# A change to a kernel

A Trainium2 kernel in raw Bass. Each change is traced through the code before it is run; then its result is given, and at the end why.

## The inputs

From the reference program:

~~~python
D_MODEL = 2048
BATCH = 1
SEQ = 256
DEPTH = 1
DEC_BATCH = 8
DEC_SEQ = 4
PAST_LEN = 1024
PAGE_SIZE = 128
A_HEADS = 8
A_DQK = 128
A_DV = 256
A_QK_W = A_HEADS * A_DQK
A_V_W = A_HEADS * A_DV
A_CHUNK = 64
GATE_CAP = 15.0
B_HEADS = 16
B_Q_LORA = 512
B_KV_LORA = 512
B_NOPE = 128
B_ROPE = 64
B_QK = B_NOPE + B_ROPE
B_V = 128
ROPE_THETA = 10000.0
Q_BLOCK = 128
ATTN_SCALE = B_QK ** -0.5
D_FF = 5632
CONV_W = 3
EPS = 1e-6
IN_SPLITS = (A_QK_W, A_QK_W, A_V_W, A_V_W, A_HEADS, A_HEADS, B_Q_LORA, B_KV_LORA, B_ROPE, D_MODEL, D_MODEL)
D_IN = sum(IN_SPLITS)
kernel_name = 'hybrid_mlstm_mla_convffn_step'
~~~

The reference program's inputs, by name, type and shape:

~~~text
x_prompt: float32 [1, 256, 2048]
x_sample: float32 [8, 4, 2048]
cache_kv_latent: float32 [1, 80, 128, 512]
cache_k_rope: float32 [1, 80, 128, 64]
state_mlstm_C: float32 [1, 8, 8, 128, 256]
state_mlstm_n: float32 [1, 8, 8, 128]
state_mlstm_m: float32 [1, 8, 8]
state_conv: float32 [1, 8, 2, 11264]
page_table: int32 [8, 8]
g_attn_norm: float32 [1, 2048]
w_in: float32 [1, 2048, 11344]
b_gates: float32 [1, 16]
g_q_a: float32 [1, 512]
w_uq: float32 [1, 512, 16, 192]
g_qk_nope_q: float32 [1, 128]
g_qk_rope_q: float32 [1, 32]
g_kv_a: float32 [1, 512]
w_uk: float32 [1, 512, 16, 128]
w_uv: float32 [1, 512, 16, 128]
g_qk_nope_k: float32 [1, 128]
g_qk_rope_k: float32 [1, 32]
g_mlstm_out: float32 [1, 2048]
w_branch_a: float32 [1, 2048, 2048]
w_branch_b: float32 [1, 2048, 2048]
w_out: float32 [1, 2048, 2048]
g_ffn_norm: float32 [1, 2048]
w_up: float32 [1, 2048, 11264]
w_conv: float32 [1, 3, 11264]
b_conv: float32 [1, 11264]
w_down: float32 [1, 5632, 2048]
~~~

## The kernel

This version passes the check below. Parts that the changes do not touch are left out, as marked.

~~~python
from contextlib import ExitStack
import math
import numpy as np
import concourse.bass as bass
from concourse import mybir
F32 = mybir.dt.float32
F32R = mybir.dt.float32r
I32 = mybir.dt.int32
ALU = mybir.AluOpType
ACT = mybir.ActivationFunctionType
AX = mybir.AxisListType
P = 128
D = 2048
KC = D // P
S_P, NB, S_S = 256, 8, 4
N_S = NB * S_S
T = S_P + N_S
# ... lines 18 to 22 left out
BH, QL, KVL, NOPE, ROPE, BV = 16, 512, 512, 128, 64, 128
LC = KVL // P
# ... lines 25 to 36 left out
class At:
    def __init__(self, c, step=0, i=None):
        self.c, self.step, self.i = c, step, i
    def __add__(self, k):
        return At(self.c + k, self.step, self.i)
    def __sub__(self, k):
        return self + (-k)
    def of(self, mul=1, add=0):
        if self.i is None:
            return self.c * mul + add
        return self.i * (self.step * mul) + (self.c * mul + add)
    def div(self, n, add=0, mul=1):
        if self.i is None:
            return (self.c // n + add) * mul
        return self.i * (self.step // n * mul) + (self.c // n + add) * mul
    def mod(self, n):
        return self.c % n
def need(eng, sem, value):
    if isinstance(value, int) and value < 1:
        return
    eng.wait_ge(sem, value)
class Own:
    def __init__(self, sem):
        self.sem, self.count = sem, At(0)
# ... lines 61 to 120 left out
    frm, to = row[:, None], row[None, :]
# ... lines 122 to 124 left out
def build(nc, A, O):
    ctx = ExitStack()
    def sb(stack, name, shape, dt=F32):
        return stack.enter_context(nc.sbuf_tensor(name, shape, dt))
    def lasting(name):
        return ctx.enter_context(nc.semaphore(name))
    phase_sems = []
    def sem(name):
        phase_sems.append(nc.alloc_semaphore(name=name))
        return phase_sems[-1]
# ... lines 135 to 144 left out
    hb_dram = nc.dram_tensor("hb_scratch", (P, BH, S_P), F32, kind="Internal").ap()
# ... lines 146 to 149 left out
    with ctx:
# ... lines 151 to 201 left out
        def w_load(sp, n, view, col, width=P, k0=0, kc=KC):
# ... lines 203 to 212 left out
        def split_lo(dve, n, width=P, kc=KC):
# ... lines 214 to 216 left out
            lo = ws["lo"][:, n.mod(2), :].rearrange("p (k m) -> p k m", m=P)[:, 0:kc, 0:width]
            dve.tensor_tensor(lo, a, h.bitcast(F32), ALU.subtract).then_inc(w_lo, 1)
        def block(pe, n, z, xH, xL, width=P, kc=KC, first=True, last=True, ready=None):
# ... lines 220 to 223 left out
            for k in range(kc):
                if ready is not None:
                    ready(k)
                hi = ws["hi"][:, n.mod(2), k * P:k * P + width]
# ... lines 228 to 230 left out
            for k in range(kc):
                lo = ws["lo"][:, n.mod(2), k * P:k * P + width]
# ... lines 233 to 246 left out
        RAW, QD = 4, P // 4
        RC = P + QD
        raw = sb(kept, "raw", [P, RAW, 4 * RC])
        raw_at = nc.sbuf_base - 16 * RAW * RC
        HH = BH * S_S // 2
        BLK, XKEY = 3 * NOPE, 2 * NOPE
        UK_HEADS = ((0, 2), (2, 5), (5, 8))
        UK_RAW = (6144, 0, 3072)
        def uk_width(g):
            return (UK_HEADS[g][1] - UK_HEADS[g][0]) * NOPE
        def uk_raw(g):
# ... lines 258 to 264 stand in the diff
        def uk_difference(g, n):
            if g == 0:
                return uk_x[:, n]
            at = 2 * n + (8 if g == 1 else 0)
            return uk_more_f[:, at * BLK:(at + 2) * BLK].rearrange("p (c w) -> p c w", c=2)
        STAGE = ARENA - 4 * 4 * KC * P
        uk_all = nc.alloc_sbuf_tensor_at("uk_all", [P, 8 * KC * P // 2 + (2 * XB + 2 * WB) // 4], F32R, offset=STAGE)
        AT_X = 4 * KC * P
        AT_Z = AT_X + 28 * (XKEY + 2 * HH)
        AT_END = AT_Z + 20 * BLK
        uk_all_f = nc.alloc_sbuf_tensor_at("uk_all_f", [P, 8 * KC * P // 2 + (2 * XB + 2 * WB) // 4], F32, offset=STAGE)
        B11, B21, B22, T1, T2, T3, T4 = range(7)
        UK_ORDER = (B11, B21, T2, T3, T1, B22, T4)
        A11, A12, S2, S3, S1, S4, A22 = range(7)
        def pair_of_blocks(buf, at, step=1):
            return buf[:, at * BLK:(at + 2 * step) * BLK].rearrange("p (c x w) -> p c x w", c=2, x=step)[:, :, 0, :]
        def uk_op(g, op, part, plain=False):
# ... lines 282 to 287 left out
            if g == 2:
                at = AT_Z + 2 * (op + 7 * part) * BLK
                return whole[:, at:at + 2 * BLK].rearrange("p (c w) -> p c w", c=2)
            if part or op == T4:
                at = 1 if op == T4 else (0, 4, 5)[op]
                return pair_of_blocks(whole, at, 2)
            return pair_of_blocks(whole, 8 + 2 * op)
        def uk_key(g, op, part, plain=False):
            x = uk_op(g, op, part, plain)
            return x[:, :, HH:HH + XKEY] if g == 0 else x
        def uk_source(g, op):
            if op >= T1:
# ... lines 300 to 306 stand in the diff
            return sum(not uk_early(m, y) for m in range(n + 1) for y in range(7 if m < n else x + 1))
        raw_in = [lasting(f"raw_in{s}") for s in range(RAW)]
        lat_v = A["cache_kv_latent"][0]
        kr_v = A["cache_k_rope"][0]
        lat_q = lat_v.rearrange("n (b j) c -> n j b c", j=QD)
        kr_q = kr_v.rearrange("n (b j) c -> n j b c", j=QD)
        uk_q = A["w_uk"][0].rearrange("(q m i) h d -> q i m (h d)", q=4, m=LC)
        def quadrant(g):
            return slice(g * QD, (g + 1) * QD)
        def page_load(sp, b, j, slot, free=None):
            v = sp.value_load(page[0:1, bass.ds(b.of(NPG, j), 1)], min_val=0, max_val=NPOOL - 1)
            if free is not None:
                need(sp, *free)
            dst = raw[:, slot, :].rearrange("p (b c) -> p b c", b=4)
            for g in range(4):
# ... lines 322 to 327 stand in the diff
        uk_v = A["w_uk"][0].rearrange("(k p) h d -> p k (h d)", p=P)
        uv_v = A["w_uv"][0].rearrange("(k p) h d -> p k (h d)", p=P)
        uq_v = A["w_uq"][0].rearrange("(k p) h e -> p k (h e)", p=P)
        nm = {x: lasting("nm_" + x) for x in ("sq", "sum", "rt", "r", "y", "hi", "lo")}
# ... lines 332 to 334 left out
        class Norm:
# ... lines 336 to 341 left out
            def add(self, pe, c):
                pe.wait_ge(nm["sq"], self.c0 + c + 1)
                pe.matmul(self.ps[:, 0:T], ones, self.buf["sq"][:, c % 2, :], start=c == 0,
                          stop=c == self.n - 1).then_inc(nm["sum"], 1)
# ... lines 346 to 348 left out
            def scalar(self, act, ready=lambda c: None):
                for c in range(self.n):
                    ready(c)
                    if c >= 2:
                        act.wait_ge(nm["sum"], self.c0 + c - 1)
                    act.activation(self.buf["sq"][:, c % 2, :], self.src[:, c, :], ACT.Square).then_inc(nm["sq"], 1)
                act.wait_ge(nm["sum"], self.c0 + self.n)
                need(act, nm["y"], self.c0)
                act.activation(self.buf["r"][:], self.ps[:, 0:T], ACT.Sqrt, scale=1.0 / (self.n * P), bias=eps).then_inc(nm["rt"], 1)
                if self.H is not None:
                    for c in range(self.n):
                        act.wait_ge(nm["y"], self.c0 + c + 1)
                        act.activation(self.H[:, c, :], self.buf["y"][:, c % 2, :], ACT.Copy).then_inc(nm["hi"], 1)
            def vector(self, dve):
# ... lines 363 to 365 left out
                for c in range(self.n):
                    if self.H is not None:
                        if c >= 2:
                            dve.wait_ge(nm["lo"], self.lo0() + c - 1)
# ... lines 370 to 380 left out
            def low(self, dve, c):
                dve.wait_ge(nm["hi"], self.h0 + c + 1)
                dve.tensor_tensor(self.L[:, c, :], self.buf["y"][:, c % 2, :], self.H[:, c, :].bitcast(F32), ALU.subtract).then_inc(nm["lo"], 1)
# ... lines 384 to 396 left out
        with ExitStack() as heads:
# ... lines 398 to 449 left out
            ho = u_reg[:, 0].rearrange("p s c -> p (s c)").rearrange("p (s a c) -> p s a c", s=2, a=2)
# ... lines 451 to 462 left out
            x_t, x_one, x_ss, x_add, x_rt, x_rc, x_dg, x_z, x_H, x_L, x_hb = (
                sem("x_" + x) for x in ("t", "one", "ss", "add", "rt", "rc", "dg", "z", "H", "L", "hb"))
# ... lines 465 to 468 left out
            a_sum, a_rt, a_rc, a_n = (sem("a_" + x) for x in ("sum", "rt", "rc", "n"))
# ... lines 470 to 475 left out
            r_t, r_sq, r_sum, r_ss, ct_t, ct_ev = (
                sem("kr_" + x) for x in ("t", "sq", "sum", "ss", "ctt", "ctev"))
            k_mm, k_sq, k_smp, k_sum, k_add, k_rt, k_rc, k_new, k_nadd, k_nrt = (
# ... lines 479 to 485 stand in the diff
            def slot_of(i):
                return (N0 + i) % 4
            def landed(eng, i):
# ... lines 489 to 491 left out
            PAIRS = BH // 2
            def uq_part(which, p):
                return ws[which][:, (p + 1) % 2, 0:LC * GW].rearrange("p (k m) -> p k m", k=LC)
            with nc.Block() as blk:
                @blk.sync
                def _(sp):
# ... lines 498 to 504 left out
                    for name, r in (("g_qk_rope_q", G_RQ), ("g_qk_rope_k", G_RK)):
                        sp.dma_start(rows[r:r + 1, :].rearrange("o (h e) -> o h e", h=4), A[name].unsqueeze(1).broadcast_to([1, 4, P // 4])).then_inc(rows_in, 16)
# ... lines 507 to 564 left out
                    def out(p):
                        sp.wait_ge(e_oev, 2 * p + 2)
                        sp.dma_start(hb_dram[:, 2 * p:2 * p + 2, :], ho[:, p % 2]).then_inc(e_st[p % 2], 16)
                    read(VCH + 1)
                    uk_again(2)
# ... lines 570 to 576 stand in the diff
                            uk_again(0)
                            read(VCH + 3)
                            uk_again(1)
                @blk.tensor
                def _(pe):
# ... lines 582 to 741 left out
                    for h in range(BH + 3):
# ... lines 743 to 747 left out
                        if h == 1:
# ... lines 749 to 752 left out
                            pe.wait_ge(q_smp, 3 * PAIRS)
# ... lines 754 to 763 left out
                        if h == 2:
                            pe.wait_ge(s_ev, 1)
                            pe.wait_ge(q_t2, PAIRS)
# ... lines 767 to 770 left out
                            pe.wait_ge(q_rot, PAIRS)
# ... lines 772 to 812 left out
                    def scores(p):
                        for a in range(2):
# ... lines 815 to 817 left out
                            elif h < 4:
                                pe.wait_ge(k_add, PAIRS)
                                pe.wait_ge(k_nadd, 1)
                            else:
                                pe.wait_ge(e_sc, h - 3)
# ... lines 823 to 840 left out
                    def values(h):
# ... lines 842 to 848 left out
                        pe.matmul(bank[7][:, P:S_P], vv[:, 1, cols], pT[:, h % 2, S_P:], start=False, stop=True).then_inc(e_o, 1)
# ... lines 850 to 871 left out
                def _(act):
# ... lines 873 to 909 left out
                    act.activation(ws["hi"][:, 1, :], stage[:, 3, :], ACT.Copy).then_inc(w_hi, 1)
# ... lines 911 to 1004 left out
                    for h in range(BH):
                        keys(h)
                        if h == 0:
                            act.wait_ge(q_ind, PAIRS)
# ... lines 1009 to 1049 left out
                    def scaled(h):
                        act.wait_ge(e_rc, h + 1)
                        for t, (c0, c1) in enumerate(((0, P), (P, 3 * P))):
                            act.activation(sm[:, h % 4, c0:c1], sm[:, h % 4, c0:c1], ACT.Copy, scale=sums[:, h % 4, t:t + 1]).then_inc(e_nm, 1)
# ... lines 1054 to 1057 left out
                    def out(h):
                        act.wait_ge(e_o, h + 1)
                        need(act, e_st[h // 2 % 2], 16 * (h // 4))
                        act.activation(ho[:, h // 2 % 2, h % 2, :], bank[7][:, 0:S_P], ACT.Copy).then_inc(e_oev, 1)
# ... lines 1062 to 1066 left out
                    scaled(0)
                    scaled(1)
                    values_of(1, 0)
                    values_of(1, 1)
                    for p in range(PAIRS):
# ... lines 1072 to 1082 stand in the diff
                        out(2 * p)
                    out(BH - 1)
                @blk.gpsimd
                def _(pool):
                    pool.wait_ge(w_landed[1], 16)
                    for g in range(4):
                        part = slice(g * 4 * P, (g + 1) * 4 * P)
# ... lines 1090 to 1092 left out
                    for p in range(PAIRS):
# ... lines 1094 to 1099 left out
                    pool.wait_ge(c_done, PAIRS)
# ... lines 1101 to 1103 left out
                    for m, g in enumerate((2, 0, 1)):
# ... lines 1105 to 1108 left out
                        pool.tensor_tensor(t1, b12, b11, ALU.subtract).then_inc(uk_diff, 1)
                        pool.tensor_tensor(t3, b22, b12, ALU.subtract).then_inc(uk_diff, 1)
                        pool.wait_ge(uk_diff, 4 * m + 1)
# ... lines 1112 to 1117 stand in the diff
                    dve.memset(ssx[:], 1.0).then_inc(x_one, 1)
                    for q in (slice(N_S, 2 * N_S), slice(2 * N_S, P)):
                        dve.memset(x_tok[q, 2, :], 0.0).then_inc(x_z, 1)
# ... lines 1121 to 1135 left out
                    for c in range(KC):
                        dve.wait_ge(x_H, c + 1)
                        dve.scalar_tensor_tensor(xnL[:, c, :], bank[4 + c % 4][:, 0:T], vec[:, G_ATTN + c:G_ATTN + c + 1], xnH[:, c, :].bitcast(F32),
                                                 ALU.mult, ALU.subtract).then_inc(x_L, 1)
                    for n in range(3):
                        dve.wait_ge(x_wh[n], 3)
                        dve.wait_ge(w_hi, n + 1)
                        dve.tensor_tensor(first_lo[n], stage[:, n, :], first_hi[n].bitcast(F32), ALU.subtract).then_inc(w_lo, 1)
# ... lines 1144 to 1151 left out
                    def uq_low(p):
# ... lines 1153 to 1158 left out
                        dve.tensor_tensor(l_[:, :, 2 * NOPE:].rearrange("p k (a e) -> p k a e", a=2), w_[:, :, :, NOPE:],
                                          h_[:, :, 2 * NOPE:].rearrange("p k (a e) -> p k a e", a=2).bitcast(F32), ALU.subtract).then_inc(uq_lo, 1)
                    dve.wait_ge(w_done, 2)
                    for n in range(3, 9):
# ... lines 1163 to 1165 left out
                        if n == 7:
                            dve.wait_ge(cq_hi, 1)
                            dve.tensor_tensor(cqL, cqT[:], cqH.bitcast(F32), ALU.subtract).then_inc(cq_lo, 1)
# ... lines 1169 to 1181 left out
                    def key_rope():
# ... lines 1183 to 1187 left out
                        dve.tensor_tensor(krr[:, :, 0:h2], rot[:, 0], rot[:, 1], ALU.subtract).then_inc(kg_r, 1)
# ... lines 1189 to 1215 left out
                    def key_norm(i):
                        dve.wait_ge(k_sum, i + 1)
                        dve.tensor_tensor(rkb[:, 2 * i:2 * i + 2, :], bank[4 + i % 2][:].rearrange("p (a s) -> p a s", a=2),
                                          ssrb[:].unsqueeze(1).broadcast_to([P, 2, S_P]), ALU.add).then_inc(k_add, 1)
# ... lines 1220 to 1223 left out
                    for h in range(BH + 3):
# ... lines 1225 to 1232 left out
                        if h == 6:
                            dve.wait_ge(qd_z, 1)
                            dve.wait_ge(qd_hi, 1)
                            dve.tensor_tensor(qLZ[0:ROPE].rearrange("p b q -> p (b q)"), bank[7][0:ROPE, :],
                                              qHH[0:ROPE].rearrange("p b q -> p (b q)").bitcast(F32), ALU.subtract).then_inc(qd_lo, 1)
# ... lines 1238 to 1252 left out
                    def soft(h):
# ... lines 1254 to 1259 left out
                        dve.scalar_tensor_tensor(s_[:, P:3 * P], b[:, P:3 * P], rq[:, 1, h:h + 1], rkb[:, h, :], ALU.mult, ALU.mult).then_inc(e_sc, 1)
                        dve.wait_ge(e_sc, h + 1)
                        tri_ = s_.rearrange("p (d c) -> p d c", d=3)[:, 0:3:2, :]
# ... lines 1263 to 1268 stand in the diff
                        dve.reciprocal(sums[:, h % 4, :], sums[:, h % 4, :]).then_inc(e_rc, 1)
                    for h in range(2):
                        soft(h)
                    norm_(0)
                    norm_(1)
                    key_inverse(PAIRS - 2)
                    key_inverse(PAIRS - 1)
# ... lines 1276 to 1288 stand in the diff
        recycle()
        def head_load(sp, h, m):
            base, mul = ((O_Q, P), (O_K, P), (O_V, DV), (O_V + P, DV), (O_O, DV), (O_O + P, DV))[m]
            w_load(sp, At(N0 + 6 * h.c + m, 6 * h.step, h.i), w_in_v, h.of(mul, base))
        xn_back, xn_last = lasting("xn_back"), lasting("xn_last")
        nm_made, nm_out = lasting("nm_made"), lasting("nm_out")
        with ExitStack() as ph:
            NJ = NPG + 1
            HQ = BH * S_S
            PR = NPG // 2
            NG = 3 * PR
            def uk_query(s, ops, part):
                w = XKEY + 2 * HH
                x = uk_all[:, AT_X:AT_X + 28 * w].rearrange("p (o t c w) -> p o t c w", o=7, t=2, c=2)
                return x[:, ops, part, :, 0:HH] if s == 0 else x[:, ops, part, :, HH + XKEY:]
# ... lines 1304 to 1309 left out
            def moving(g, op, part, c, s):
# ... lines 1311 to 1313 left out
                return x[:, 0:XKEY + HH] if s == 0 else x[:, HH:]
            def key_part(g, s):
                return slice(HH, HH + XKEY) if g == 0 and s == 0 else slice(0, uk_width(g))
            def query_part(s):
                return slice(0, HH) if s == 0 else slice(XKEY, XKEY + HH)
# ... lines 1319 to 1321 left out
                return b.of(PR, i + 1)
            def early(b, G):
                return b.i is None and b.c == 0 and G < 0
# ... lines 1325 to 1330 stand in the diff
            assert nc.sbuf_base == DEAD
            sb(ph, "room", [P, 16 * BLK + 8 * XKEY])
            vals = nc.alloc_sbuf_tensor_at("vals", [P, 4, KVL], F32, offset=DEAD + 4 * 16 * BLK)
            q_raw = nc.alloc_sbuf_tensor_at("q_raw", [P, LC, HQ], F32, offset=STAGE + 4 * AT_END)
# ... lines 1335 to 1340 stand in the diff
            su = sb(ph, "su", [P, 4, BLK])
            C11, C22, C21, C12 = (cb[:, n] for n in range(4))
            s1, u4 = su[:, 0], su[:, 1]
            rows_r = sb(ph, "rows_r", [P, 4, ROPE])
            mxp = sb(ph, "mxp", [P, P])
            mxw = nc.alloc_sbuf_tensor_at("mxw", [HQ, P], F32, offset=krr_at)
# ... lines 1347 to 1352 left out
            psums = nc.alloc_sbuf_tensor_at("psums", [P, 2, HQ], F32, offset=krr_at + 4 * P)
# ... lines 1354 to 1372 left out
            c_rows = cb[:].rearrange("p n w -> p (n w)")[0:N_S, 0:KVL]
            g_in, g_pe, g_act, g_cp, g_a, g_z, g_m, g_f = (sem("g_" + x) for x in ("in", "pe", "act", "cp", "a", "z", "m", "f"))
            f_uv, f_hq, f_hq2, f_wh = sem("f_uv"), sem("f_hq"), sem("f_hq2"), sem("f_wh")
            first_raw, first_hi = stage[:, N0 % 4, :], ws["hi"][:, N0 % 2, :]
# ... lines 1377 to 1383 stand in the diff
            k_p = {n: sem(f"k_p{n}") for n in range(1, 8)}
            k_rope = sem("k_rope")
            e_s1, e_u2, e_u4, e_q11, e_q12, e_q21, e_q22 = (sem("t_" + x) for x in ("s1", "u2", "u4", "q11", "q12", "q21", "q22"))
            e_c11, e_c21, e_c22, e_r11, e_r12, e_r21, e_r22, e_sc12, e_sc, e_rope = (sem("t_" + x) for x in ("c11", "c21", "c22", "r11", "r12", "r21", "r22", "sc12", "sc", "rope"))
            f_kz, f_mz, f_cr, f_cn, f_cnh = (sem("f_" + x) for x in ("kz", "mz", "cr", "cn", "cnh"))
            (f_neg, f_sn, f_sn1, f_scn, f_ra, f_rr, f_rc, f_sev, f_snc, f_m8, f_mxp,
             f_mt, f_mc, f_mw, f_mb, f_sub, f_ex, f_p8, f_ps, f_sum, f_o, f_rs, f_ol, f_ot, f_oev, f_h, f_hev) = (
                sem("f_" + x) for x in ("neg", "sn", "sn1", "scn", "ra", "rr", "rc", "sev", "snc",
                                        "m8", "mxp", "mt", "mc", "mw", "mb", "sub", "ex", "p8", "ps", "sum", "o", "rs", "ol", "ot", "oev", "h", "hev"))
            new_seen = C("new_seen").rearrange("p (b s) -> p b s", b=NB)
            def latents(op):
                return (latT[:, 0, 0:2 * P], latT[:, 0, 2 * P:4 * P], sT[:, 1], latT[:, 1, 0:2 * P], sT[:, 0], latT[:, 0, 0:2 * P], latT[:, 1, 2 * P:4 * P])[op]
# ... lines 1396 to 1412 left out
            with nc.Block() as blk:
                @blk.sync
                def _(sp):
# ... lines 1416 to 1432 left out
                    def last_rows(b, j):
                        v = page_of(b, j)
                        sp.wait_ge(f_t, b.of(NPG, j + 1))
                        sp.dma_start(raw[:, j % RAW, 0:KVL], lat_v[bass.ds(v, 1)].rearrange("o p c -> (o p) c")).then_inc(vl_in, 16)
                    def uv_load(j):
                        sp.dma_start(uv_of(j), uv_v[:, :, j * 512:(j + 1) * 512]).then_inc(uv_in, 16)
                    def batch(b, post, last):
                        for i in range(PR):
                            if post and i == 1:
                                if b.i is None and b.c == 1:
                                    sp.wait_ge(uk_lo, uk_count(2, 6))
                                for j in range(4):
                                    value_rows(b - 1, j)
                            if not last or i == 0:
                                ahead(b, i + 3)
                            if post and i == 2:
                                for j in range(4, NPG):
                                    value_rows(b - 1, j)
# ... lines 1451 to 1456 stand in the diff
                    sp.dma_start(n_rows, A["state_mlstm_n"][0].rearrange("b h d -> (b h) d")).then_inc(g_in, 16)
                    middle, end = batches(batch)
                    with sp.Fori(1, NB // 2 - 1) as i:
# ... lines 1460 to 1494 left out
                    sp.dma_start(hbs_dram, hs).then_inc(e_st[0], 16)
                @blk.tensor
                def _(pe):
                    def product(b, G, out, a, op, sem_, first):
# ... lines 1499 to 1505 stand in the diff
                            hi, lo = (lat[:, a, part, c * P:(c + 1) * P] for part in range(2))
                            pe.matmul(out, hi, moving(g, op, 0, c, s), start=first and c == 0, stop=False, skip_group_check=not first)
                            pe.matmul(out, hi, moving(g, op, 1, c, s), start=False, stop=False, skip_group_check=not first)
                            mm = pe.matmul(out, lo, moving(g, op, 0, c, s), start=False, stop=c == 1, skip_group_check=not first)
                        mm.then_inc(sem_, 1)
                    def p1(b, G):
                        if G == 0:
                            pe.wait_ge(q_part, 1 if b.i is None and b.c == 0 else b.of(3, 3))
# ... lines 1514 to 1523 left out
                    def p6(b, G):
                        pe.wait_ge(e_s1, upto(b, G))
                        if b.i is None and b.c == 0 and G == 0:
                            pe.wait_ge(q_part, 3)
# ... lines 1528 to 1537 left out
                    def ropes(b, i):
                        pe.wait_ge(f_rl, pairs(b, i))
# ... lines 1540 to 1663 left out
                    def block_high(n):
                        pe.wait_ge(w_hi, n + 1)
                        pe.wait_ge(z_free[n % 4], n // 4)
                        for k in range(KC):
# ... lines 1668 to 1671 left out
                            hi = ws["hi"][:, n % 2, k * P:(k + 1) * P]
# ... lines 1673 to 1694 left out
                    pe.wait_ge(e_sc, pairs(b, PR - 1))
# ... lines 1696 to 1709 left out
                def _(act):
# ... lines 1711 to 1725 left out
                    def square(b, G, x, made, done):
                        act.wait_ge(made, upto(b, G))
                        p_ = key_part(group_of(b, G), b.mod(2))
                        act.activation(x[:, p_], x[:, p_], ACT.Square).then_inc(done, 1)
                    def square12(b, G):
                        act.wait_ge(k_p[3], upto(b, G))
                        need(act, e_r12, upto(b, G - 1))
                        p_ = key_part(group_of(b, G), b.mod(2))
                        act.activation(C12[:, p_], bA[G % 2][:, p_], ACT.Square).then_inc(e_q12, 1)
                    def split(b, i, op):
                        if i >= PR:
                            b, i = b + 1, i - PR
                        prod = k_p[(1, 2, 6, 7, 5, 3, 4)[op]]
                        need(act, prod, upto(b, 3 * i - 1))
                        if op in (A11, A12, A22):
                            act.wait_ge(f_t, b.of(NPG, 2 * i + (2 if op == A22 else 1)))
                        else:
                            act.wait_ge(f_sum4, b.of(4 * PR, 4 * i + (2, 3, 1, 4)[op - 2]))
                        act.activation(lat[:, op, 0, :], latents(op), ACT.Copy).then_inc(a_hi, 1)
                    def rope_high(b, i):
                        if i >= PR:
                            b, i = b + 1, i - PR
                        act.wait_ge(f_t, b.of(NPG, 2 * i + 2))
                        need(act, k_rope, pairs(b, i - 1))
                        act.activation(rope[:], latT[:, :, KVL:], ACT.Copy).then_inc(f_rh, 1)
                    def rope_squares(b, i):
                        for j in (2 * i, 2 * i + 1):
                            act.wait_ge(rr_in[j % 4], b.of(32, 16 * (j // 4 + 1)))
                            need(act, f_ss, b.of(NPG, j - 1))
                            act.activation(sqr[:, j % 2], rows_r[:, j % 4, :], ACT.Square, accum_out=ssr[:, b.mod(2), j:j + 1]).then_inc(f_ss, 1)
                    def query_high(b):
                        s = b.mod(2)
                        act.wait_ge(q_tmp, b.of(1, 1))
                        act.activation(uk_query(s, slice(0, 2), 0), q_raw[:, :, 0:HH].rearrange("p (o c) w -> p o c w", o=2), ACT.Copy).then_inc(q_hi, 1)
                        act.activation(uk_query(s, slice(2, 3), 0), q_raw[:, 2:, HH:].unsqueeze(1), ACT.Copy).then_inc(q_hi, 1)
                    def query_sum_high(b):
                        s = b.mod(2)
                        act.wait_ge(q_add, b.of(4, 4))
                        act.activation(uk_query(s, slice(3, 7), 0), q_sum[:], ACT.Copy).then_inc(q_hi, 1)
# ... lines 1765 to 1772 left out
                    def uk_high(n, x):
                        g, op = (0, 2, 1)[n], UK_ORDER[x]
                        if x == 0:
                            act.wait_ge(uk_land[g], 128)
                            if n == 1:
                                for m in range(2):
                                    act.wait_ge(e_st[m], BH * 4)
                            if n == 2:
                                act.wait_ge(uk_lo, uk_count(1, 6))
                        if not uk_early(n, x):
                            act.activation(uk_key(g, op, 0), uk_source(g, op), ACT.Copy).then_inc(uk_hi, 1)
# ... lines 1784 to 1833 left out
                    def gates(j):
# ... lines 1835 to 1841 left out
                            act.activation(li[:], g3[:, :, 0:AH], ACT.Copy, scale=CAP).then_inc(g_act, 1)
                        if j == 5:
                            act.wait_ge(g_cp, 2)
# ... lines 1845 to 1851 stand in the diff
                    uk_high(0, 2)
                    split(At(0), 0, S2)
                    query_sum_high(At(0))
                    uk_high(0, 3)
                    split(At(0), 0, S3)
# ... lines 1857 to 1860 left out
                    split(At(0), 0, S1)
# ... lines 1862 to 1894 left out
                def _(pool):
                    def sums(b, i, n):
                        if i >= PR:
                            b, i = b + 1, i - PR
                        if n == 0:
                            pool.wait_ge(f_t, b.of(NPG, 2 * i + 2))
# ... lines 1901 to 1905 left out
                        pool.tensor_tensor(out, x, y, how).then_inc(f_sum4, 1)
                    def low(b, i, op):
                        if i >= PR:
                            b, i = b + 1, i - PR
                        pool.wait_ge(a_hi, b.of(7 * PR, 7 * i + op + 1))
                        need(pool, a_lo, b.of(7 * PR, 7 * i + op))
                        pool.tensor_tensor(lat[:, op, 1, :], latents(op), lat[:, op, 0, :].bitcast(F32), ALU.subtract).then_inc(a_lo, 1)
                    def query_sums(b):
# ... lines 1914 to 1916 left out
                        for n, (out, x, y) in enumerate(((t1, q12, q11), (t2, q22, t1), (t4, q21, t2), (t3, q22, q12))):
                            need(pool, q_add, b.of(4, n))
                            pool.tensor_tensor(out, x, y, ALU.subtract).then_inc(q_add, 1)
                    def query_low(b, parts):
                        s = b.mod(2)
                        for n, (ops, x) in list(enumerate(((slice(0, 2), q_raw[:, :, 0:HH].rearrange("p (o c) w -> p o c w", o=2)),
                                                           (slice(2, 3), q_raw[:, 2:, HH:].unsqueeze(1)), (slice(3, 7), q_sum[:]))))[parts]:
                            pool.wait_ge(q_hi, b.of(3, n + 1))
                            need(pool, q_part, b.of(3, n))
                            ins = pool.tensor_tensor(uk_query(s, ops, 1), x, uk_query(s, ops, 0).bitcast(F32), ALU.subtract)
                            ins.then_inc(q_part, 1)
                    def batch(b, post, last):
                        for i in range(PR):
# ... lines 1930 to 1933 left out
                            if i == 1 and not last:
                                pool.wait_ge(a_lo, b.of(7 * PR, 7 * i + 7))
                                query_sums(b + 1)
                            if not end_:
# ... lines 1938 to 1941 left out
                                pool.wait_ge(f_sum4, b.of(4 * PR, 4 * (i + 1) + 3))
                                low(b, i + 1, A11)
                                low(b, i + 1, A12)
                                pool.wait_ge(a_lo, b.of(7 * PR, 7 * (i + 1) + 2))
                                sums(b, i + 1, 3)
                                pool.wait_ge(f_sum4, b.of(4 * PR, 4 * (i + 1) + 4))
                                low(b, i + 1, S2)
                                low(b, i + 1, S3)
                            if i == 1 and not last:
                                pool.wait_ge(a_lo, b.of(7 * PR, 7 * (i + 1) + 4))
# ... lines 1952 to 1958 stand in the diff
                    for n, t_ in enumerate((ga[:], nb_[:], dif[:], M[:], run)):
                        need(pool, g_z, n)
                        pool.memset(t_, 0.0).then_inc(g_z, 1)
# ... lines 1962 to 1967 left out
                def _(dve):
# ... lines 1969 to 2009 left out
                    def turn(b, i):
                        if i >= PR:
                            b, i = b + 1, i - PR
                        need(dve, a_lo, b.of(7 * PR, 7 * i))
                        need(dve, f_rl, b.of(PR, i))
                        for x in range(2):
                            j = 2 * i + x
                            dve.wait_ge(raw_in[j % RAW], b.of(128 * NPG // RAW, 128 * (j // RAW + 1)))
                            dve.transpose(latT[:, x, :].rearrange("p (m b j) -> p m b j", b=4, j=QD), raw[:, j % RAW, :].rearrange("p (b m i) -> p m b i", b=4, i=QD)).then_inc(f_t, 1)
                    def rope_low(b, i):
                        if i >= PR:
                            b, i = b + 1, i - PR
                        dve.wait_ge(f_rh, pairs(b, i))
                        low = rope[ROPE:]
                        dve.tensor_tensor(low, latT[ROPE:, :, KVL:], low.bitcast(F32), ALU.subtract).then_inc(f_rl, 1)
                    def next_queries(b):
                        need(dve, q_part, b.of(3))
                        dve.tensor_copy(q_raw[:], qlat_pages[:, :, bass.ds(b.of(), 1), :].rearrange("p k o q -> p k (o q)")).then_inc(q_tmp, 1)
                    def scale_a(b):
                        a = b.mod(2)
                        dve.wait_ge(e_r21, upto(b, NG - 1))
                        dve.wait_ge(f_ss, b.of(NPG, NPG))
                        dve.tensor_tensor(rk[:, a], rk[:, a], ssr[:, a, :].unsqueeze(2).broadcast_to([P, NPG, BH]), ALU.add).then_inc(f_ra, 1)
                    def scale_b(b):
# ... lines 2034 to 2037 left out
                        dve.wait_ge(e_sc, pairs(b, PR - 1))
                        x_ = sc[:, a, 0:NPG, :].rearrange("p j (h s) -> p (j h) s", s=S_S)
                        dve.tensor_tensor(x_, x_, rk[:, a].rearrange("p j h -> p (j h)").unsqueeze(2).broadcast_to([P, NPG * BH, S_S]), ALU.mult).then_inc(f_sev, 1)
# ... lines 2041 to 2055 left out
                    def less(b):
# ... lines 2057 to 2059 left out
                        dve.tensor_tensor(sc[:, a, 0:NPG, :], sc[:, a, 0:NPG, :], mb.unsqueeze(1).broadcast_to([P, NPG, HQ]), ALU.subtract).then_inc(f_sub, 1)
                        dve.tensor_tensor(sc[0:N_S, a, NPG, :], sc[0:N_S, a, NPG, :], mb[0:N_S], ALU.subtract).then_inc(f_sub, 1)
# ... lines 2062 to 2082 left out
                    def uk_low(n, x):
                        g, op = (0, 2, 1)[n], UK_ORDER[x]
                        if uk_early(n, x):
                            return
                        dve.wait_ge(uk_hi, uk_count(n, x))
                        dve.tensor_tensor(uk_key(g, op, 1), uk_source(g, op), uk_key(g, op, 0).bitcast(F32), ALU.subtract).then_inc(uk_lo, 1)
                    def new_scores():
                        dve.wait_ge(f_sn, 1)
                        dve.tensor_tensor(scn[:], bV[0:N_S, :].rearrange("p (b h s) -> p b h s", b=NB, h=BH),
                                          rk_new[0:N_S].unsqueeze(1).unsqueeze(3).broadcast_to([N_S, NB, BH, S_S]), ALU.mult).then_inc(f_sn1, 1)
                        dve.wait_ge(f_sn1, 1)
                        dve.tensor_tensor(scn[:], scn[:], new_seen.unsqueeze(2).broadcast_to([N_S, NB, BH, S_S]), ALU.add).then_inc(f_scn, 1)
# ... lines 2095 to 2155 left out
                    def gates(j):
                        b6 = bank[6]
                        if j == 0:
                            dve.wait_ge(g_in, 16 * 6)
                            dve.tensor_tensor(g3[:], gate_tok[:], gb[:].unsqueeze(1).broadcast_to([P, 3, 2 * AH]), ALU.add).then_inc(g_cp, 1)
# ... lines 2161 to 2189 left out
                        if j == 4:
# ... lines 2191 to 2200 left out
                            dve.tensor_tensor(dif[0:N_S, 7, :], m0s[:], M[0:N_S, 1, 2, :], ALU.subtract).then_inc(g_cp, 1)
                        if j == 6:
# ... lines 2203 to 2205 left out
                            dve.tensor_tensor(decm[:], dif[0:N_S, 7, :].unsqueeze(1).broadcast_to([N_S, NB, AH]),
                                              C("first_of_b").unsqueeze(2).broadcast_to([N_S, NB, AH]), ALU.mult).then_inc(g_a, 1)
# ... lines 2208 to 2214 left out
                    def first_sum(n):
                        a11, a12, a21, a22 = latents(A11), latents(A12), latents(S3), latents(A22)
                        out_, x, y_, how = ((latents(S1), a21, a22, ALU.add), (latents(S2), latents(S1), a11, ALU.subtract),
                                            (a21, a11, a21, ALU.subtract), (latents(S4), a12, latents(S2), ALU.subtract))[n]
                        need(dve, f_sum4, n)
                        need(dve, a_lo, (0, 0, 0, 2)[n])
                        dve.tensor_tensor(out_, x, y_, how).then_inc(f_sum4, 1)
                    def first_low(op):
# ... lines 2223 to 2231 stand in the diff
                    first_low(A12)
                    first_sum(1)
                    rope_low(At(0), 0)
                    first_sum(2)
                    uk_low(0, 2)
                    first_low(S2)
                    uk_low(0, 3)
                    first_low(S3)
                    uk_low(0, 4)
                    first_low(S1)
# ... lines 2242 to 2244 left out
                    dve.tensor_tensor(low, bM[ROPE:, 0:N_S], low.bitcast(F32), ALU.subtract).then_inc(f_neg, 1)
# ... lines 2246 to 2292 left out
        with ExitStack() as ph:
# ... lines 2294 to 2433 left out
            def heads_scalar(act):
# ... lines 2435 to 2457 left out
                def step(h, j):
# ... lines 2459 to 2469 left out
                    if j == 2:
# ... lines 2471 to 2473 left out
                        if h.i is None and h.c == 0:
                            act.wait_ge(e_st[0], 16 * (BH // 4 + 1))
# ... lines 2476 to 2510 left out
            def heads_gpsimd(pool):
                def step(h, j):
                    if j == 0:
# ... lines 2514 to 2520 left out
                        pool.tensor_tensor(km[:], kw[:, 2, :].unsqueeze(1).broadcast_to([P, 2, DQK]),
                                           C("row_of").unsqueeze(2).broadcast_to([P, 2, DQK]), ALU.mult).then_inc(H["km"], 1)
# ... lines 2523 to 2526 left out
            def heads_vector(dve):
                def step(h, j):
# ... lines 2529 to 2538 left out
                    if j == 1:
# ... lines 2540 to 2548 left out
                        dve.tensor_tensor(sc_[0:N_S, 3 * P:].rearrange("p (g s) -> p g s", g=4),
                                          bank[5][0:N_S, 3 * P:3 * P + N_S].unsqueeze(1).broadcast_to([N_S, 4, N_S]),
                                          W[0:N_S, 3 * P:].unsqueeze(1).broadcast_to([N_S, 4, N_S]), ALU.mult).then_inc(H["sc"], 1)
# ... lines 2552 to 2571 left out
                    if j == 3:
# ... lines 2573 to 2578 left out
                        for c in range(2):
                            dve.wait_ge(H["H"], h.of(2, c + 1))
                            at = bass.ds(h.of(2, c), 1)
                            dve.tensor_tensor(haL[:, at, :].rearrange("p o t -> p (o t)"), yh[:, c, :],
                                              haH[:, at, :].rearrange("p o t -> p (o t)").bitcast(F32), ALU.subtract).then_inc(H["L"], 1)
# ... lines 2584 to 2640 left out
        def branch_sync(sp):
# ... lines 2642 to 2644 left out
            for s in range(2):
                sp.wait_ge(e_st[s], 16 * (BH // 4 + 1 - s))
            sp.dma_start(hb[:, :, 0:S_P], hb_dram).then_inc(hb_in, 16)
# ... lines 2648 to 2702 left out
        def branch_vector(dve):
            for i in range(GATES):
                n = At(N_A + GATES + i)
                split_lo(dve, n + 1)
                for j, (p, q0, q1) in enumerate(HB_PIECES):
                    if p == i:
                        dve.wait_ge(hb_h, j + 1)
                        dve.tensor_tensor(hbL[:, q0:q1, :], hb[:, q0:q1, :], hbH[:, q0:q1, :].bitcast(F32), ALU.subtract).then_inc(hb_l, 1)
# ... lines 2711 to 2720 left out
            def low(q):
                dve.wait_ge(b_h, q.of(1, 1))
                dve.tensor_tensor(chunk(haL, q), chunk(hT, q), chunk(haH, q).bitcast(F32), ALU.subtract).then_inc(b_l, 1)
# ... lines 2724 to 2803 left out
        with nc.Block() as blk:
# ... lines 2805 to 2862 left out
            def _(pe):
# ... lines 2864 to 2877 left out
                def first_block(n):
# ... lines 2879 to 2881 left out
                    for k in range(KC):
                        pe.wait_ge(n_L, k + 1)
                        hi = ws["hi"][:, n.mod(2), k * P:(k + 1) * P]
# ... lines 2885 to 2890 left out
                    for k in range(KC):
                        lo = ws["lo"][:, n.mod(2), k * P:(k + 1) * P]
# ... lines 2893 to 3174 left out
~~~

## The check

Each version is built for the chip and then run in the instruction-level simulator with its race detector on. The run must end, and the outputs must be finite and agree with the reference within bounds. A version can fail by a data race, a semaphore race, a deadlock, NaN or inf, wrong values, a read of memory that it has not written, or a refusal by the build. The simulator fills memory that was never written with NaN and refuses most reads of bytes that still belong to an earlier tile.

## Change 1, to the kernel above

~~~diff
--- before.py
+++ after.py
@@ -258,7 +258,10 @@
             w = uk_width(g)
             flat = stage[:].rearrange("p s w -> p (s w)")
             return flat[:, UK_RAW[g]:UK_RAW[g] + 2 * LC * w].rearrange("p (k n w) -> p k n w", k=LC, n=2)
-        DEAD = nc.sbuf_base + 4 * BH * T
+        LAT, DEAD = nc.sbuf_base, nc.sbuf_base + 4 * BH * T
+        LAT_T = DEAD + 4 * (16 * BLK + 8 * XKEY)
+        first_lat = nc.alloc_sbuf_tensor_at("first_lat", [P, 2, 2 * P], F32R, offset=LAT)
+        first_latT = nc.alloc_sbuf_tensor_at("first_latT", [P, 2, KVL + P], F32, offset=LAT_T)
         uk_more = nc.alloc_sbuf_tensor_at("uk_more", [P, 16 * BLK], F32R, offset=DEAD)
         uk_more_f = nc.alloc_sbuf_tensor_at("uk_more_f", [P, 16 * BLK], F32, offset=DEAD)
         uk_x = nc.alloc_sbuf_tensor_at("uk_x", [P, 4, 2, XKEY], F32, offset=DEAD + 4 * 16 * BLK)
@@ -300,7 +303,7 @@
                 return uk_difference(g, op - T1)
             k0, n = ((0, 0), (2, 0), (2, 1))[op]
             return uk_raw(g)[:, k0:k0 + 2, n]
-        UK_EARLY = {(0, T2), (0, T3), (0, T4), (2, T1), (2, T2)}
+        UK_EARLY = {(0, T2), (0, T3), (0, T4), (2, T1), (2, T2), (0, B11)}
         def uk_early(n, x):
             return ((0, 2, 1)[n], UK_ORDER[x]) in UK_EARLY
         def uk_count(n, x):
@@ -322,6 +325,7 @@
                 sp.dma_start(dst[quadrant(g), :, 0:P], lat_q[bass.ds(v, 1), :, :, g * P:(g + 1) * P].rearrange("o j b c -> (o j) b c")).then_inc(raw_in[slot], 16)
                 sp.dma_start(dst[quadrant(g), :, P:], kr_q[bass.ds(v, 1), :, :, g % 2 * QD:(g % 2 + 1) * QD].rearrange("o j b c -> (o j) b c")).then_inc(raw_in[slot], 16)
         page_in, uv_in = lasting("page_in"), lasting("uv_in")
+        f_t, a_hi, a_lo = lasting("p_t"), lasting("p_hi"), lasting("p_lo")
         uk_land = [lasting(f"uk_land{g}") for g in range(3)]
         uk_diff = lasting("uk_diff")
         e_st = [lasting("e_st0"), lasting("e_st1")]
@@ -479,7 +483,7 @@
                 sem("k_" + x) for x in ("mm", "sq", "smp", "sum", "add", "rt", "rc", "new", "nadd", "nrt"))
             u_t, u_ev, u_q, u_ab, u_abt, u_h = (sem("uk_" + x) for x in ("t", "ev", "q", "ab", "abt", "h"))
             v_mm, v_ev = sem("vv_mm"), sem("vv_ev")
-            uk_eh, uk_el = sem("uk_eh"), sem("uk_el")
+            uk_eh, uk_el, uk_ph, uk_pl = (sem("uk_" + x) for x in ("eh", "el", "ph", "pl"))
             qd_mm, qd_z, qd_hi, qd_lo = (sem("qd_" + x) for x in ("mm", "z", "hi", "lo"))
             e_s, e_sc, e_sm, e_mx, e_ex, e_rc, e_nm, e_t, e_tev, e_o, e_oev = (
                 sem("e_" + x) for x in ("s", "sc", "sm", "mx", "ex", "rc", "nm", "t", "tev", "o", "oev"))
@@ -570,7 +574,7 @@
                     sp.wait_ge(page_in, 16)
                     for j in range(RAW):
                         page_load(sp, At(0), j, j)
-                    for p in range(PAIRS):
+                    for p in range(PAIRS - 1):
                         out(p)
                         if p == 2:
                             read(VCH + 2)
@@ -1072,11 +1076,17 @@
                         turned_p(2 * p)
                         if p:
                             out(2 * p - 1)
+                        if p + 1 == PAIRS:
+                            act.wait_ge(f_t, 1)
+                            act.activation(first_lat[:, 0, :], first_latT[:, 0, 0:2 * P], ACT.Copy).then_inc(a_hi, 1)
                         turned_p(2 * p + 1)
                         if p + 1 < PAIRS:
                             exps(2 * p + 2)
+                            if p + 2 == PAIRS:
+                                scaled(2 * p + 2)
                             exps(2 * p + 3)
-                            scaled(2 * p + 2)
+                            if p + 2 < PAIRS:
+                                scaled(2 * p + 2)
                             scaled(2 * p + 3)
                         if p < 4:
                             values_of(2 + p // 2, p % 2)
@@ -1112,6 +1122,13 @@
                         pool.tensor_tensor(t2, b22, t1, ALU.subtract).then_inc(uk_diff, 1)
                         pool.wait_ge(uk_diff, 4 * m + 3)
                         pool.tensor_tensor(t4, b21, t2, ALU.subtract).then_inc(uk_diff, 1)
+                    pool.wait_ge(uk_diff, 12)
+                    pool.wait_ge(e_sc, BH)
+                    pool.wait_ge(e_o, 10)
+                    for n, (g, op) in enumerate(((0, B11), (2, T1))):
+                        pool.tensor_copy(uk_key(g, op, 0), uk_source(g, op)).then_inc(uk_ph, 1)
+                        pool.wait_ge(uk_ph, n + 1)
+                        pool.tensor_tensor(uk_key(g, op, 1), uk_source(g, op), uk_key(g, op, 0).bitcast(F32), ALU.subtract).then_inc(uk_pl, 1)
                 @blk.vector
                 def _(dve):
                     dve.memset(rows[:], 0.0).then_inc(rows_zero, 1)
@@ -1263,6 +1280,8 @@
                         dve.tensor_tensor(tri_, tri_, tri.unsqueeze(1).broadcast_to([P, 2, P]), ALU.add).then_inc(e_sm, 1)
                         dve.wait_ge(e_sm, h + 1)
                         for t, (c0, c1) in enumerate(((0, P), (P, 3 * P))):
+                            if h == BH - 1 and t == 0:
+                                norm_(h - 1)
                             dve.tensor_reduce(mx[:, h % 4, t:t + 1], s_[:, c0:c1], AX.X, ALU.max, negate=True).then_inc(e_mx, 1)
                     def norm_(h):
                         dve.wait_ge(e_ex, 2 * h + 2)
@@ -1276,13 +1295,19 @@
                     for h in range(2, BH, 2):
                         soft(h)
                         soft(h + 1)
-                        norm_(h)
+                        if h + 2 < BH:
+                            norm_(h)
                         norm_(h + 1)
-                    early = ((0, T2), (0, T3), (0, T4), (2, T1), (2, T2))
+                    for x in range(2):
+                        dve.wait_ge(raw_in[x], 128)
+                        dve.transpose(first_latT[:, x, :].rearrange("p (m b j) -> p m b j", b=4, j=QD), raw[:, x, :].rearrange("p (b m i) -> p m b i", b=4, i=QD)).then_inc(f_t, 1)
+                    early = ((0, T2), (0, T3), (0, T4), (2, T2))
                     dve.wait_ge(uk_diff, 8)
                     dve.wait_ge(e_sc, BH)
                     for g, op in early:
                         dve.tensor_copy(uk_key(g, op, 0), uk_source(g, op)).then_inc(uk_eh, 1)
+                    dve.wait_ge(a_hi, 1)
+                    dve.tensor_tensor(first_lat[:, 1, :], first_latT[:, 0, 0:2 * P], first_lat[:, 0, :].bitcast(F32), ALU.subtract).then_inc(a_lo, 1)
                     for n, (g, op) in enumerate(early):
                         dve.wait_ge(uk_eh, n + 1)
                         dve.tensor_tensor(uk_key(g, op, 1), uk_source(g, op), uk_key(g, op, 0).bitcast(F32), ALU.subtract).then_inc(uk_el, 1)
@@ -1325,6 +1350,7 @@
             bA, bE, bD, bV, bM, bR = (bank[0], bank[1]), bank[2], (bank[4], bank[5]), bank[3], bank[6], bank[7]
             qlat_pages = qlat[:].rearrange("p k b h s -> p k b (h s)")
             uv_lat = nc.alloc_sbuf_tensor_at("uv_lat", [P, KC * P], F32, offset=nc.sbuf_base)
+            assert nc.sbuf_base == LAT
             lat = sb(ph, "lat", [P, 7, 2, 2 * P], F32R)
             sT = sb(ph, "sT", [P, 2, 2 * P])
             ol = sb(ph, "ol", [P, KVL])
@@ -1335,6 +1361,7 @@
             q_sum = nc.alloc_sbuf_tensor_at("q_sum", [P, 4, 2, HH], F32, offset=STAGE + 4 * (AT_END + 2 * P))
             cnT = nc.alloc_sbuf_tensor_at("cnT", [P, LC, N_S], F32, offset=STAGE + 4 * (AT_END + 4 * P))
             krrS = nc.alloc_sbuf_tensor_at("krrS", [P, P], F32R, offset=STAGE + 4 * (AT_END + 5 * P))
+            assert nc.sbuf_base == LAT_T
             latT = sb(ph, "latT", [P, 2, KVL + P])
             rope = sb(ph, "rope", [P, 2, P], F32R)
             cb = sb(ph, "cb", [P, 4, BLK])
@@ -1377,7 +1404,7 @@
             first_half, second_half = slice(0, KC * P // 2), slice(KC * P // 2, KC * P)
             q_tmp, q_add, q_hi, q_part = (sem("qs_" + x) for x in ("tmp", "add", "hi", "part"))
             uk_hi, uk_lo = (sem("uk_" + x) for x in ("hi", "lo"))
-            f_t, f_sum4, a_hi, a_lo, f_rh, f_rl, f_ss = (sem("p_" + x) for x in ("t", "sum", "hi", "lo", "rh", "rl", "ss"))
+            f_sum4, f_rh, f_rl, f_ss = (sem("p_" + x) for x in ("sum", "rh", "rl", "ss"))
             rr_in = [sem(f"rr_in{n}") for n in range(4)]
             v_in = [sem(f"v_in{n}") for n in range(4)]
             vl_in = sem("vl_in")
@@ -1451,6 +1478,7 @@
                     for j in range(4):
                         rope_rows(At(0), j)
                     ahead(At(0), 2)
+                    sp.dma_start(hb_dram[:, BH - 2:BH, :], ho[:, (PAIRS - 1) % 2]).then_inc(e_st[(PAIRS - 1) % 2], 16)
                     sp.dma_start(gb[:], A["b_gates"].broadcast_to([P, 2 * AH])).then_inc(g_in, 16)
                     for s in range(S_S):
                         sp.dma_start(m0s[s:N_S:S_S, :], A["state_mlstm_m"][0]).then_inc(g_in, 16)
@@ -1499,7 +1527,7 @@
                         g, s = group_of(b, G), b.mod(2)
                         out = out[:, 0:width(g)]
                         if b.i is None and b.c == 0 and 0 <= G < 3:
-                            pe.wait_ge(uk_lo, uk_count(G, UK_ORDER.index(op)))
+                            need(pe, uk_lo, uk_count(G, UK_ORDER.index(op)))
                         if G % 3 == 0:
                             pe.wait_ge(a_lo, b.of(7 * PR, 7 * (G // 3) + a + 1))
                         for c in range(2):
@@ -1845,7 +1873,6 @@
                             act.activation(dif[:], dif[:], ACT.Exp).then_inc(g_act, 1)
                     uk_high(0, 0)
                     query_high(At(0))
-                    split(At(0), 0, A11)
                     uk_high(0, 1)
                     split(At(0), 0, A12)
                     rope_high(At(0), 0)
@@ -1952,7 +1979,6 @@
                                 query_low(b + 1, slice(0, 3))
                                 pool.wait_ge(q_part, (b + 1).of(3, 3))
                     pool.memset(krrS[:].bitcast(F32), 0.0).then_inc(f_kz, 1)
-                    query_low(At(0), slice(0, 2))
                     query_sums(At(0))
                     query_low(At(0), slice(2, 3))
                     pool.memset(mxp[:], 0.0).then_inc(f_mz, 1)
@@ -2223,9 +2249,11 @@
                         dve.wait_ge(a_hi, op + 1)
                         dve.tensor_tensor(lat[:, op, 1, :], latents(op), lat[:, op, 0, :].bitcast(F32), ALU.subtract).then_inc(a_lo, 1)
                     next_queries(At(0))
-                    turn(At(0), 0)
-                    uk_low(0, 0)
-                    first_low(A11)
+                    for n, (ops, x) in enumerate(((slice(0, 2), q_raw[:, :, 0:HH].rearrange("p (o c) w -> p o c w", o=2)),
+                                                  (slice(2, 3), q_raw[:, 2:, HH:].unsqueeze(1)))):
+                        dve.wait_ge(q_hi, n + 1)
+                        need(dve, q_part, n)
+                        dve.tensor_tensor(uk_query(0, ops, 1), x, uk_query(0, ops, 0).bitcast(F32), ALU.subtract).then_inc(q_part, 1)
                     uk_low(0, 1)
                     dve.wait_ge(f_t, 2)
                     first_sum(0)
~~~

### Trace

1. Hunks in order.
 - a: names LAT, LAT_T; adds `first_lat` (2 KiB a partition) and `first_latT` (5 KiB).
 - b: (0, B11) joins UK_EARLY.
 - c: `f_t`, `a_hi`, `a_lo` become lasting.
 - d: new semaphores uk_ph, uk_pl.
 - e: SP stores pairs 0 to 6 only.
 - f: ScalarE gets the A11 high copy at p = 7 and an earlier scaled(14).
 - g: Pool makes (0, B11) and (2, T1), high and low.
 - h: norm_(14) moves inside soft(15).
 - i: VectorE transposes pages 0 and 1 and makes the A11 low part in the heads block.
 - j: two asserts.
 - k: the next block's semaphore list shrinks.
 - l: the last `ho` store moves to the next block.
 - m: PE wait goes through `need`.
 - n: split(A11), turn(0,0), uk_low(0,0) and first_low(A11) go; query_low parts 0 and 1 move from Pool to VectorE.

2. Do the addresses agree? HH = 32, XKEY = 256, BLK = 384, T = 288. `lat` is 7*2*256 = 3584 words, `sT` 512, `ol` 512, together 4608 = 16*288. The kept assert says the base after `ol` is DEAD, so the base before `lat` is DEAD - 4*4608 = LAT. `room` is 16*384 + 8*256 = 8192 words, so `latT` starts at DEAD + 32768 = LAT_T; the tensors between are placed by offset. Both asserts hold. `first_lat[:, 0]` and `[:, 1]` are `lat[:, 0, 0]` and `lat[:, 0, 1]`; `first_latT` has the shape of `latT`. Later reads hit the same bytes under another name.

3. Does the count for the UK weights hold? UK_ORDER[0] is B11 and n = 0 is g = 0, so uk_count(0,0) = 0 and uk_count(0,1) = 1. PE's wait for B11 becomes `need(pe, uk_lo, 0)`, which returns. uk_high(0,0) keeps only its landing wait. uk_high(0,1) makes uk_hi 1, and uk_low(0,1) waits for 1. The other thresholds come from uk_count too. B11's bytes now come from the previous block, as T2's do, whose own value is not covered by a uk_lo increment either.

4. Pool's additions. uk_source(0, B11) is `uk_raw(0)[:, 0:2, 0]`, shape [P,2,256], in stage words 6144 to 8191. Pool waits `uk_diff` 12, which follows its own difference operations reading b11, so the load had landed. uk_key(0, B11) is [P,2,256]; (2, T1) is [P,2,384] on both sides. All operands are in SBUF, which is legal for Pool. Each low waits `uk_ph` n + 1, so the copy is complete first, as the Trainium skill's GPSIMD page asks where a reader might cross cores.

5. Could the B11 destination, just past the stage in the arena, still be read? Pool waits `e_o` 10, that is values(9), which needs turned_p(9). ScalarE issues that at p = 4, after `values_of(3, 1)` at p = 3. ScalarE is strict FIFO, so every value product evacuated there was already awaited. That covers the value weights. Where `vv` lies is left out. (2, T1) has the address it had and a stronger wait.

6. Does the reordering lock up? VectorE in soft(15) reaches norm_(14), which waits e_ex 30. That needs exps(14), which needs e_mx 30 from soft(14), already issued. On ScalarE exps(14) at p = 6 precedes scaled(14), which needs e_rc 15 from norm_(14); neither needs soft(15)'s maxima. Then exps(15) needs e_mx 32, which VectorE issues after norm_(14). Pair 14 and 15 each get one norm_: h = 14 is skipped in the loop and called inside, 15 is called after. No cycle and no lost count.

7. The transposes. `raw_in[0]` and `raw_in[1]` get 8 DMAs of 16 = 128 each, and the waits are 128. ScalarE waits f_t 1 at p = 7. VectorE reaches that after norm_(15), which needs exps(15), issued at p = 6. VectorE then waits a_hi 1, behind uk_diff 8 and e_sc 16; Pool does not wait for a_hi. ScalarE reads `first_latT[:, 0]`, written by the first transpose. The low subtraction waits a_hi 1, which implies the same transpose. No cycle.

8. Are the LAT and LAT_T bytes still live? The 4608-word block at LAT has the size of 16 heads by T. The write touches its first 512 words, about heads 0 and 1. It follows f_t 1, hence all soft calls and all score products. If it is a query or key buffer, it is finished. The owner of LAT_T's 5 KiB in the heads block is left out; VectorE reaches it after every soft and norm_, but ScalarE scaling and PE value products still run. This stays open, without a printed conflict.

9. Counts in the next block. f_t starts at 2, a_hi at 1, a_lo at 1. split(A12) makes a_hi 2, and first_low(A12) waits op + 1 = 2. PE's A11 product waits a_lo 1. `dve.wait_ge(f_t, 2)` and rope_high's 2 hold. Reloads of raw slots 0 and 1 gated on f_t come after both transposes finished. `recycle()` follows the heads block; the three semaphores moved from `sem` to `lasting`, which keeps them out of `phase_sems`.

10. Queries. VectorE issues next_queries, then waits q_hi 1 and 2 from query_high, which waits only q_tmp 1 after a landed weight. It increments q_part to 1 and 2, the second after `need(dve, q_part, 1)`. Pool's third waits q_hi 3 and q_part 2, so increments from two engines are ordered. Does Pool's query_sums lose its wait on q_raw with the removed call? In the batch loop query_sums(b + 1) precedes query_low(b + 1), so it has to carry its own q_tmp wait, on left-out lines. Views and shapes match query_low's.

11. The moved store. `e_st[1]` gets p = 1, 3, 5 in heads, 48, then 64 from the moved DMA. uk_high(1, 0) waits BH*4 = 64 on both before group 2's high parts are written, and branch_sync waits 80 and 64. All are met. Could `ho` be overwritten first? Before the change the last read could also still be in flight when this block began, and its guard is the same e_st wait; writers ahead of that guard would have raced already. out(15) is written in the heads block and SP no longer waits e_oev 16. The order rests on the block's end and `recycle()`, as the early UK values do. Before the store SP runs `ahead(At(0), 2)`, whose slots 0 and 1 were freed with f_t already 2, so ScalarE's e_st wait cannot be circular.

12. Semaphore number grows by 5 in the heads block and by 3 in later blocks outside this one; the total cannot be formed.

13. Weighing. Every printed count, shape and address closes. The riskiest new access is the transpose into `first_latT` during the attention tail, whose previous owner is not printed; next is B11's destination, closed for weights by `pool.wait_ge(e_o, 10)`. If something fails, a data race there comes first. The forecast is a pass.

Verdict before the run: it passes the check (chance of passing: 77 in 100).

### Result

The version read memory that it had not written, or went out of bounds.

~~~text
RuntimeError: Attempt to read data for sbuf tensor latT (id: 82) accessed memory that's potentially conflicting with
  - first_latT_51 (line 264, 
~~~

## Trying a fix

The message, cut after "line 264,", refuses a read through `latT` because `first_latT` still owns the bytes. VectorE's two transposes now write pages 0 and 1 through `first_latT`, at LAT_T. The next block allocates a second tensor, `latT`, at that address; with `turn(At(0), 0)` removed, nothing writes it before `first_sum`, `split(A12)` or `rope_high` reads it. Equal addresses do not make it the same tensor. The definition of `first_latT` together with `latT = sb(...)` set this off. `first_lat` and `lat` repeat the slip: A11's halves are written through the first, and PE reads the second. The repair must carry one tensor through both blocks. Copying would undo the early work, so the early tensors take the full shape, and the later allocations only reserve their space.

~~~diff
--- before.py
+++ after.py
@@ -261,5 +261,5 @@
         LAT, DEAD = nc.sbuf_base, nc.sbuf_base + 4 * BH * T
         LAT_T = DEAD + 4 * (16 * BLK + 8 * XKEY)
-        first_lat = nc.alloc_sbuf_tensor_at("first_lat", [P, 2, 2 * P], F32R, offset=LAT)
+        first_lat = nc.alloc_sbuf_tensor_at("first_lat", [P, 7, 2, 2 * P], F32R, offset=LAT)
         first_latT = nc.alloc_sbuf_tensor_at("first_latT", [P, 2, KVL + P], F32, offset=LAT_T)
         uk_more = nc.alloc_sbuf_tensor_at("uk_more", [P, 16 * BLK], F32R, offset=DEAD)
@@ -1079,5 +1079,5 @@
                         if p + 1 == PAIRS:
                             act.wait_ge(f_t, 1)
-                            act.activation(first_lat[:, 0, :], first_latT[:, 0, 0:2 * P], ACT.Copy).then_inc(a_hi, 1)
+                            act.activation(first_lat[:, 0, 0, :], first_latT[:, 0, 0:2 * P], ACT.Copy).then_inc(a_hi, 1)
                         turned_p(2 * p + 1)
                         if p + 1 < PAIRS:
@@ -1308,5 +1308,5 @@
                         dve.tensor_copy(uk_key(g, op, 0), uk_source(g, op)).then_inc(uk_eh, 1)
                     dve.wait_ge(a_hi, 1)
-                    dve.tensor_tensor(first_lat[:, 1, :], first_latT[:, 0, 0:2 * P], first_lat[:, 0, :].bitcast(F32), ALU.subtract).then_inc(a_lo, 1)
+                    dve.tensor_tensor(first_lat[:, 0, 1, :], first_latT[:, 0, 0:2 * P], first_lat[:, 0, 0, :].bitcast(F32), ALU.subtract).then_inc(a_lo, 1)
                     for n, (g, op) in enumerate(early):
                         dve.wait_ge(uk_eh, n + 1)
@@ -1352,5 +1352,6 @@
             uv_lat = nc.alloc_sbuf_tensor_at("uv_lat", [P, KC * P], F32, offset=nc.sbuf_base)
             assert nc.sbuf_base == LAT
-            lat = sb(ph, "lat", [P, 7, 2, 2 * P], F32R)
+            sb(ph, "lat_room", [P, 7, 2, 2 * P], F32R)
+            lat = first_lat
             sT = sb(ph, "sT", [P, 2, 2 * P])
             ol = sb(ph, "ol", [P, KVL])
@@ -1363,5 +1364,6 @@
             krrS = nc.alloc_sbuf_tensor_at("krrS", [P, P], F32R, offset=STAGE + 4 * (AT_END + 5 * P))
             assert nc.sbuf_base == LAT_T
-            latT = sb(ph, "latT", [P, 2, KVL + P])
+            sb(ph, "latT_room", [P, 2, KVL + P])
+            latT = first_latT
             rope = sb(ph, "rope", [P, 2, P], F32R)
             cb = sb(ph, "cb", [P, 4, BLK])
~~~

Writes and reads of the pages and of A11 now go through one tensor each, at unchanged addresses. The reserved rooms keep both asserts and every later base as they were, and no count moves. The full `first_lat` spans more bytes during the heads block, but only its first 512 words are written there. What remains is a second fault behind the first, likely in the moved `ho` store or in a left-out owner; that weighs less than the printed cure. Chance of passing: 82 in 100.

The patched version deadlocked.

~~~text
DeadlockException: Deadlock detected!
simulate(): machine quiescent with 20 timeline(s) still parked — deadlock:
  core 0 I-11376: parked on SemWait { wait: SyncWait { sync_type: semaphore, id: 131, ant_name: Some("e_st1"), wait_mode: sem_ge_imm, wait_value: Some(64), wait_reg: None }, receive_overhead_ns: 8 }
  core 0 I-11377: parked on DeviceAcquire { device: Engine { engine: Activation, component: WAIT_STAGE }, role: OTHER, parts: DeviceParts { mask: 65535, mode: 0 } }
  core 0 I-11379: parked on DeviceAcquire { device: Engine { engine: Activation, component: WAIT_STAGE }, role: OTHER, parts: DeviceParts { mask: 65535, mode: 0 } }
  core 0 I-11381: parked on DeviceAcquire { device: Engine { engine: Activation, component: WAIT_STAGE }, role: OTHER, parts: DeviceParts { mask: 65535, mode: 0 } }
[cut]
~~~

### A second try, on top of the first

The first fault is gone as far as the cut message shows: no refused read is printed, and one it hid appears. ScalarE is parked on `e_st1` for 64, the wait in `uk_high(1, 0)`; the other entries are activations queued behind it. The heads block gives `e_st[1]` three stores, p = 1, 3 and 5, so 48; only the store moved by the change adds 16. It stands behind `rope_rows` and `ahead(At(0), 2)`. Slots 0 and 1 are free with `f_t` at 2, but `ahead` likely also refills `rows_r`, whose four slots `rope_squares` frees through `f_ss`. ScalarE likely issues `rope_squares` after `uk_high(1, 0)`, which closes a cycle; step 11 looked at `f_t` alone. The store must precede every wait that depends on ScalarE's progress, so it goes ahead of `rope_rows` too.

~~~diff
--- before.py
+++ after.py
@@ -1478,8 +1478,8 @@
                                 for j in range(4, NPG):
                                     value_rows(b - 1, j)
+                    sp.dma_start(hb_dram[:, BH - 2:BH, :], ho[:, (PAIRS - 1) % 2]).then_inc(e_st[(PAIRS - 1) % 2], 16)
                     for j in range(4):
                         rope_rows(At(0), j)
                     ahead(At(0), 2)
-                    sp.dma_start(hb_dram[:, BH - 2:BH, :], ho[:, (PAIRS - 1) % 2]).then_inc(e_st[(PAIRS - 1) % 2], 16)
                     sp.dma_start(gb[:], A["b_gates"].broadcast_to([P, 2 * AH])).then_inc(g_in, 16)
                     for s in range(S_S):
~~~

The store now waits for nothing in those lines, since `out(15)` finished in the heads block, so `e_st[1]` reaches 64 whatever `ahead` waits for. The other transfers keep their order, and no count changes. The risk is a writer over `ho` ahead of the `e_st` guard; starting the read earlier does not enlarge it. A wait on left-out lines before these, or a further hidden fault in the untested rest, weighs somewhat more. Chance of passing: 80 in 100.

The patched version passed the check.

The run confirms that one tensor through both blocks ends the refusal and that the earlier store ends the deadlock; it was not run on a chip. For the refusal the patch only quiets the check, since the same bytes are written and read under one name; moving the store changes the order of issue. The early work is kept. The part played by `rows_r` and `f_ss` was a guess at left-out lines. "every wait that depends on ScalarE's progress" is too wide: only progress past `uk_high(1, 0)` counts. Neither room line was tested alone.

## Why change 1 failed

The rule for the first fault comes from the check's text: most reads of bytes that still belong to an earlier tile are refused; equal address and shape do not pass ownership on. Before the change `turn(At(0), 0)`, `split(At(0), 0, A11)` and `first_low(A11)` wrote the bytes under the names that read them. The data already lay at the address read, so this refusal is the checker's objection only.

The second fault has another rule: an increment that a wait needs may not stand, on its own queue, behind anything that needs progress past that wait. Before the change SP issued all eight `ho` stores in the heads block, so both counts were certain to reach 64 without anything from the next block. The run bears out that something in `rope_rows` or `ahead(At(0), 2)` held the moved store back, since moving it above them was enough; which wait did so stands on left-out lines.

On a chip. Only the checker objects to the refused read; by the code and the pages no harm to the result on a chip follows from it (not run).

The trace in hindsight. Step 2 stopped too early. "Later reads hit the same bytes under another name" is true, and it is the deciding fact, but the step did not hold it against the check's rule on bytes that belong to an earlier tile. Step 9 checked only counts for the removed `turn(At(0), 0)` and `first_low(A11)`, not who then writes `latT` and `lat` under those names. The printed code showed it: `latents(op)` reads `latT`, and PE reads `lat[:, a, part, ...]`.

Step 11 was the second slip. Its "All are met" was false for the wait for 64 on `e_st[1]`. It concluded that "ScalarE's e_st wait cannot be circular" from the raw slots and `f_t`, with the body of `ahead` left out; the run of the first patch deadlocked there. Step 13 named the transpose's previous owner as the riskiest point, and neither the next reader nor the moved store; its forecasts of a pass and of a data race as the first failure were both wrong. The addresses of step 2 and the counts of step 9 hold.

To carry over. When work moves between blocks, check two things: that, for this checker, each later read uses the handle that wrote the bytes, and that each moved increment stands before every wait on its own queue that needs progress past the wait it serves. Equal addresses settle the first no more than a final count settles the second.
